# A change to a kernel

A Trainium2 kernel in raw Bass. Each change is traced through the code before it is run; then its result is given, and at the end why.

## The inputs

From the reference program:

~~~python
D_MODEL = 1024
BATCH = 1
SEQ = 256
DEPTH = 2
N_EVEN = (DEPTH + 1) // 2
N_ODD = DEPTH // 2
NORM_EPS = 1e-6
SSD_HEAD_DIM = 64
SSD_HEADS = 16
SSD_GROUPS = 2
SSD_HEADS_PER_GROUP = SSD_HEADS // SSD_GROUPS
SSD_STATE = 128
SSD_CHUNK = 128
CONV_WIDTH = 4
D_SSM = SSD_HEADS * SSD_HEAD_DIM
CONV_DIM = D_SSM + 2 * SSD_GROUPS * SSD_STATE
GLA_HEADS = 4
GLA_KEY_DIM = D_MODEL // 2
GLA_VAL_DIM = D_MODEL
GLA_HEAD_K = GLA_KEY_DIM // GLA_HEADS
GLA_HEAD_V = GLA_VAL_DIM // GLA_HEADS
GLA_GATE_RANK = 16
GLA_GATE_NORM = 16.0
GLA_CHUNK = 64
IN_SIZES = (D_SSM, CONV_DIM, SSD_HEADS, GLA_KEY_DIM, GLA_KEY_DIM, GLA_VAL_DIM, GLA_VAL_DIM, GLA_GATE_RANK)
IN_COLS = sum(IN_SIZES)
MIX_WIDTH = D_SSM + GLA_VAL_DIM
MLA_HEADS = 16
MLA_NOPE = 64
MLA_ROPE = 32
MLA_V = 64
MLA_Q_RANK = 384
MLA_KV_RANK = 256
ROPE_THETA = 10000.0
ATTN_BLOCK = 128
FFN_HIDDEN = -(-(8 * D_MODEL) // (3 * 256)) * 256
N_RET_HEADS = 4
RET_HEAD_DIM = 128
RET_WIDTH = N_RET_HEADS * RET_HEAD_DIM
def setup_inputs(seed=0):
    out = dict(first_inputs(seed))
    for name, value in second_inputs(seed + 1).items():
        if name != "x":
            out[name + "_2"] = value
    return out
def setup_inputs(seed=0):
    import zlib
    import numpy as np
    out = dict(_drawn_inputs(seed))
    spreads = {}
    factors = {'ssd_norm': 3.811,
     'gla_gk_b': 2.731,
     'gla_norm': 6.016,
     'mix_norm_odd': 8.0,
     'q_lora_norm': 8.0,
     'kv_lora_norm': 8.0,
     'q_nope_norm': 8.0,
     'q_rope_norm': 8.0,
     'k_nope_norm': 8.0,
     'k_rope_norm': 8.0,
     'ffn_norm': 2.72,
     'ret_norm_g_2': 31.237,
     'pool_scale_2': 22.693,
     'conv_b_pw1_2': 31.591,
     'conv_b_dw_2': 46.308,
     'conv_ln_g_2': 108.736,
     'conv_ln_b_2': 200.0,
     'conv_b_pw2_2': 200.0,
     'mixer_norm_g_2': 2.877,
     'ffn_norm_g_2': 8.0}
    for name, (base, spread) in spreads.items():
        noise = np.random.default_rng([zlib.crc32(name.encode()), seed]).standard_normal(out[name].shape)
        drawn = base * np.exp(spread * noise) if base else spread * noise
        out[name] = jnp.asarray(drawn.astype(out[name].dtype))
    for name, factor in factors.items():
        out[name] = (out[name] * factor).astype(out[name].dtype)
    return out
~~~

## The kernel

This version passes the check below. Parts that the changes do not touch are left out, as marked.

~~~python
from contextlib import ExitStack
import numpy as np
import concourse.bass as bass
from concourse import mybir
F32 = mybir.dt.float32
F32R = mybir.dt.float32r
I32 = mybir.dt.int32
U32 = mybir.dt.uint32
ALU = mybir.AluOpType
ACT = mybir.ActivationFunctionType
AX = mybir.AxisListType.X
P = 128
# ... lines 13 to 99 left out
    def at(self, name):
        return self.value.get(name, (None, 0))
# ... lines 102 to 112 left out
        self.turn = 0
        self.tenant = {}
        self.kept = set()
        self.spots = spots
    def take(self, name, bank=None, keep=False):
# ... lines 118 to 122 left out
        gone = self.tenant.get(bank)
        self.tenant[bank] = name + ".gone"
        self.spots[name] = bank
# ... lines 126 to 130 left out
        self.arena, self.at = arena, 0
# ... lines 132 to 142 left out
def f32(ap):
    return ap.bitcast(F32)
# ... lines 145 to 153 left out
        self.S = room(1536, 2, 3)
# ... lines 155 to 186 left out
        self.PT = [room(512) for _ in range(2)]
# ... lines 188 to 240 left out
MLA_BLOCKS = [("q", 0, 16, 32, 64), ("q", 0, 8, 64, 0), ("q", 8, 8, 64, 0), ("k", 0, 8, 64, 0), ("k", 8, 8, 64, 0),
              ("v", 0, 8, 64, 0), ("v", 8, 8, 64, 0)]
MLA_ROUNDS = [x for h in range(0, 16, 4) for x in ((0, h, 4), (1, h, 2), (1, h + 2, 2))]
# ... lines 244 to 246 left out
def build(nc, d_x, d_ws, d_cols, d_c0, d_c1, d_c2, d_gkw2, d_poolw, d_rows, d_pos, d_diag, d_out):
    ctx = ExitStack()
    with ctx:
# ... lines 250 to 254 left out
        both = sb("both", [P, SLOTS, 512], F32R)
        ahi, alo = both[:, :, 0:256], both[:, :, 256:512]
# ... lines 257 to 273 left out
        sig, at, last = tally.sig, tally.at, tally.last
        spots = {}
# ... lines 276 to 287 left out
        def col(name, i=0, n=1, parts=P):
            if name == "gains":
                return raw[:, 0, 256 + i:257 + i]
            a = COLS[name][0] + i
            return cols[0:parts, a:a + n]
        def width(n):
            return PLAN[abs(n)][2] * PLAN[abs(n)][4]
        def bank(name):
            return banks[spots.get(name, 0)]
# ... lines 297 to 313 left out
        def sp_program(e):
# ... lines 315 to 323 left out
            for p, n in enumerate(ORDER[3:], 3):
# ... lines 325 to 347 left out
                if old == 0:
                    e.wait_ge(*at("xlo0.7"))
# ... lines 350 to 360 left out
        def pe_program(e):
            ring = Ring(spots)
            def claim(name, b=None, keep=False):
                b, gone = ring.take(name, b, keep)
                if gone:
                    e.wait_ge(*at(gone))
                return banks[b]
# ... lines 368 to 382 left out
            def stationary(key, n, b, done):
                wh, wl = weights(n)
                for i in range(2):
                    for k in range(8):
                        if n == 1 and i == 0 and k in (2, 4, 6):
                            e.wait_ge(*at({2: "lo1.c", 4: "lo1.b", 6: "lo1.d"}[k]))
                        m = mm3(b[:, 256 * i:256 * i + 256], wh[:, k, 128 * i:128 * i + 128],
                                wl[:, k, 128 * i:128 * i + 128], ahi[:, k, :], alo[:, k, :], k == 0, k == 7)
                m.then_inc(*sig(key, done, f"done{n}"))
            def paired(key, n, names, spot, done, mid=None):
                wh, wl = weights(n)
                for i in range(2):
# ... lines 395 to 397 left out
                    for k in range(8):
# ... lines 399 to 401 left out
                        m = e.matmul(b[:, 256:512], wl[:, k, fs], ahi[:, k, :], start=False, stop=k == 7,
                                     skip_group_check=True)
                    m.then_inc(*sig(key, f"{done}.{i}", *([f"done{n}"] if i else [])))
            def moving(key, n, bs, ncols, k0, done=None, first=None, mid=None, at_k=2):
                wh, wl = weights(n)
                kk = PLAN[n][2]
                for k in range(kk):
# ... lines 409 to 412 left out
                    for t in range(2):
                        m = mm3(bs[t][:, 0:ncols], ahi[:, k0 + k, 128 * t:128 * t + 128],
                                alo[:, k0 + k, 128 * t:128 * t + 128], wh[:, k, :], wl[:, k, :],
# ... lines 416 to 419 left out
            def rows_out(key, s, n, bs, slots, ready, first, final, mid=None):
                wh, wl = weights(n)
                for i, (t, c) in enumerate(((0, 0), (1, 0), (0, 1), (1, 1)) if mid else ((0, 0), (0, 1), (1, 0), (1, 1))):
                    if mid and i == 3:
                        mid()
                    for k, slot in enumerate(slots):
                        if i == 0:
                            e.wait_ge(*at(ready[k]))
                        m = mm3(bs[2 * t + c][:, :], ahi[:, slot, 128 * t:128 * t + 128],
                                alo[:, slot, 128 * t:128 * t + 128], wh[:, k, half(c)], wl[:, k, half(c)],
# ... lines 430 to 432 left out
                m.then_inc(*sig(key, f"done{n}", f"sum{s}.11"))
            def turn_half(key, s, c):
                for t in range(2):
                    e.wait_ge(*at(xname(s, t, c)))
                for j in range(4 * c, 4 * c + 4):
                    if j % 2 == 0:
                        b = claim(f"xT{s}.{j // 2}", (j // 2) if s % 2 or not c else j // 2 + 2)
                    for t in range(2):
                        o = 256 * (j % 2) + 128 * t
                        m = tr(b[:, o:o + 128], xt[:, t, 128 * j:128 * j + 128])
                    if j % 2:
                        m.then_inc(*sig(key, f"xT{s}.{j // 2}"))
            def opened(key, n, names, done, s):
                wh, wl = weights(n)
                for k0 in (0, 4):
                    for i in range(2):
# ... lines 449 to 451 left out
                        for k in range(k0, k0 + 4):
# ... lines 453 to 457 left out
                            m = e.matmul(b[:, 256:512], wl[:, k, fs], ahi[:, k, :], start=False, stop=k == 7,
# ... lines 459 to 471 left out
            def ssd_stage():
# ... lines 473 to 477 left out
                bs = [claim(f"xT0.{i}") for i in range(4)]
                for t in range(2):
                    for j in range(8):
                        if j in (0, 3):
                            e.wait_ge(*at(f"xn{t}{j // 3}"))
                        o = 256 * (j % 2) + 128 * t
                        m = tr(bs[j // 2][:, o:o + 128], T.zs[:, t, 128 * j:128 * j + 128])
                        if t and j % 2:
                            m.then_inc(*sig(key, f"xT0.{j // 2}"))
                b = claim("small")
                wh, wl = weights(0)
                for k in range(8):
                    e.wait_ge(*at(f"xlo0.{k}"))
                    m = mm3(b[0:32, 0:256], wh[:, k, :], wl[:, k, :], ahi[:, k, :], alo[:, k, :], k == 0, k == 7)
                m.then_inc(*sig(key, "small", "done0"))
                def turn_xs(t, c):
                    b = claim(f"xs{t}{c}")
                    e.wait_ge(*at("conv2"))
# ... lines 496 to 512 left out
                def outputs(n):
# ... lines 514 to 537 left out
                    ring.kept.discard(spots[f"Y{c}{g}"])
# ... lines 539 to 565 left out
                def head(h, spot=None):
                    vs = slice(256 * h, 256 * h + 256)
                    s_ = T.S[:, h % 2]
                    b = claim(f"o{h}", spot)
                    e.wait_ge(*at(f"S{h}"))
# ... lines 571 to 618 left out
                def turn(j):
# ... lines 620 to 623 left out
                for c in range(4):
# ... lines 625 to 637 left out
                    else:
                        head(3, 5)
                        turn(0)
# ... lines 641 to 653 left out
                turn(1)
                bs = open_out(0)
                ring.over = (0, 1, 2, 3)
                for j in range(8):
# ... lines 658 to 660 left out
                    if j < 6:
                        turn(j + 2)
# ... lines 663 to 684 left out
            def mla_stage():
                key, T = "pe.mla", mla
                ring.over, ring.turn = tuple(range(8)), 6
# ... lines 688 to 695 left out
                def project(bi):
                    kind, h0, nh, d, o0 = MLA_BLOCKS[bi]
# ... lines 698 to 701 left out
                    for t in range(2):
                        b = claim(f"pj{bi}.{t}")
                        for k in range(kk):
# ... lines 705 to 707 left out
                            m = mm3(b[:, :], ahi[:, slot, 128 * t:128 * t + 128], alo[:, slot, 128 * t:128 * t + 128],
                                    wh[:, k, cc:cc + 512], wl[:, k, cc:cc + 512], k == 0, k == kk - 1)
                        fin = t == 1 and (kind == "q" or bi in (4, 6))
# ... lines 711 to 717 stand in the diff
                            for t in range(2):
                                m = tr(b[0:96, 256 * i + 128 * t:256 * i + 128 * t + 128], src[:, t, 2 * hp + i, :])
                        m.then_inc(*sig(key, f"{name}T{hp}"))
# ... lines 721 to 727 stand in the diff
                        m = e.matmul(b[:, nk * h:nk * h + nk], T.qT[0:96, h0 + h, 128 * t:128 * t + 128],
                                     T.kT[0:96, h0 + h, 0:nk], start=True, stop=True)
                    m.then_inc(*sig(key, f"Sm{i}"))
                def turn_p(i):
# ... lines 732 to 735 left out
                    m.then_inc(*sig(key, f"PT{i}"))
                def mix(i):
                    t, h0, nh = MLA_ROUNDS[i]
                    j = i // 3
                    if i % 3 == 0:
                        claim(f"mix{j}", (4, 5, 0, None)[j], keep=True)
                    ob = bank(f"mix{j}")
# ... lines 743 to 749 stand in the diff
                            m = e.matmul(ob[:, 64 * hh:64 * hh + 64], T.PT[i % 2][:, pp:pp + 128],
                                         T.v[:, kt, 64 * (h0 + h):64 * (h0 + h) + 64], start=kt == 0, stop=kt == t)
                    m.then_inc(*sig(key, f"mixm{i}"))
                    if i % 3 == 1 and j:
                        ring.kept.discard(spots[f"mix{j - 1}"])
                    if i == 11:
                        ring.kept.discard(spots["mix3"])
                def turn(j):
                    turn_slots(key, f"at{j}", lambda t, i: T.o[:, t, 128 * (2 * j + i):128 * (2 * j + i) + 128], 2,
                               f"att{j}")
                def out(j, mid=None):
                    rows_out(key, 2, CHUNK["w_o", j], bs, OUT_SLOTS[j], (f"alo{j}.0", f"alo{j}.1"), j == 0, j == 3, mid)
# ... lines 762 to 765 left out
                for hp in range(3):
                    turn_heads(hp)
                for i in range(12):
                    if i == 11:
                        ring.over = (0, 1, 2, 3)
# ... lines 771 to 776 stand in the diff
                        turn_p(i - 2)
                    if 3 <= i < 11:
                        mix(i - 3)
                    if i in (8, 10):
                        turn(i // 2 - 4)
# ... lines 782 to 787 left out
                out(1, lambda: turn(2))
                mix(10)
                mix(11)
                out(2, lambda: turn(3))
                out(3, lambda: turn_half("pe.ffn1", 3, 0))
            def ret_stage():
                key, T = "pe.ret", ret
                ring.over, ring.turn = tuple(range(8)), 6
                def turn_qk(name, src):
                    for hp in range(2):
                        b = claim(f"r{name}t{hp}")
                        e.wait_ge(*at(f"r{name}1"))
                        for i in range(2):
                            for t in range(2):
                                h = 2 * hp + i
                                m = tr(b[:, 256 * i + 128 * t:256 * i + 128 * t + 128],
                                       src[:, t, 128 * h:128 * h + 128])
                        m.then_inc(*sig(key, f"r{name}T{hp}"))
# ... lines 806 to 883 left out
            def conf_stage():
# ... lines 885 to 911 left out
                def turn(t, c, spot):
# ... lines 913 to 960 left out
                for ft in (5, 6, 7):
                    ring.take(f"acc{ft}", 5 + ft % 3)
# ... lines 963 to 967 left out
                taps(7, "tp7.1", 4, slice(128, 256), 10, lambda: turn(0, 0, 3))
                turn(0, 1, 2)
# ... lines 970 to 972 left out
                out_part(0, 1, b0, lambda: turn(1, 0, 1))
                turn(1, 1, 0)
# ... lines 975 to 988 left out
        def act_program(e):
            def hi(n):
# ... lines 991 to 995 left out
                e.activation(split_parts(n)[0], raw_part(n), ACT.Copy).then_inc(*sig("act.hi", f"hi{n}"))
            def run(key, name, out, a, func, **kw):
                e.activation(out, a, func, **kw).then_inc(*sig(key, *([name] if name else [])))
            def own():
                e.wait_ge(*last("act"))
            def squares(key, s, t, c, spot):
                e.wait_ge(*at(xname(s, t, c)))
                i = 2 * t + c
                run(key, f"sq{s}.{t}{c}", banks[spot][:, :], xt[:, t, half(c)], ACT.Square, scale=1.0 / 32.0,
# ... lines 1005 to 1007 left out
            def fill_x(key, s, gname, g0, part=range(4)):
                for i in part:
                    e.wait_ge(*at(f"xT{s}.{i}"))
                    for j in range(2):
                        k = 2 * i + j
                        run(key, f"xhi{s}.{k}", ahi[:, k, :], bank(f"xT{s}.{i}")[:, 256 * j:256 * j + 256], ACT.Copy,
                            scale=col(gname, g0 + k))
            def opening(key, s, gname, g0, n):
                squares(key, s, 0, 0, 4)
                squares(key, s, 1, 0, 6)
                fill_x(key, s, gname, g0, (0, 1))
                hi(n)
                squares(key, s, 0, 1, 5)
                fill_x(key, s, gname, g0, (2, 3))
                squares(key, s, 1, 1, 7)
            def fill(key, turned, slots, names, gains, free=None):
# ... lines 1024 to 1026 left out
                for j, slot in enumerate(slots):
                    kw = {} if gains[j] is None else {"scale": gains[j]}
                    run(key, names[j], ahi[:, slot, :], bank(turned)[:, 256 * j:256 * j + 256], ACT.Copy, **kw)
            def ssd_stage():
                key, T = "act.ssd", ssd
                e.dma_start(ident, d_c0[:, 0:128]).then_inc(*sig("act.ident", "in.ident", by=16))
                for t in range(2):
                    squares(key, 0, t, 0, 2 * t)
                for t in range(2):
                    e.wait_ge(*at(f"r0.{t}"))
                    run(key, f"xn{t}0", T.zs[:, t, 0:384], xt[:, t, 0:384], ACT.Copy, scale=st[:, 4 + t:5 + t])
                e.wait_ge(*at("raw0"))
                fill_x(key, 0, "gains", 0)
                e.wait_ge(*at("raw1"))
                e.activation(whi[:, 1, 1024:2048], raw[:, 1, 1024:2048], ACT.Copy).then_inc(*sig("act.hi", "hi1.b"))
                e.wait_ge(*at("in.cols"))
                hi(2)
                def exps(n):
                    e.wait_ge(*at(f"d{n}"))
                    run(key, f"e{n}", T.M[:, n % 3, :], T.M[:, n % 3, :], ACT.Exp)
                def pv_copy(g):
                    e.wait_ge(*at(f"pvm{g}"))
                    run(key, f"pv{g}", T.pv[:, g, :], bank(f"pv{g}")[:, :], ACT.Copy)
# ... lines 1050 to 1058 left out
                for j in range(6):
# ... lines 1060 to 1064 left out
                    run(key, None, T.xbc[:, 2 * j:2 * j + 2, 3:259], cut(b[:, :], 2), ACT.Copy)
                    for i in range(2):
                        ft = 2 * j + i
                        run(key, f"acc{ft}", T.acc[:, ft, :], b[:, 256 * i:256 * i + 256], ACT.Identity,
                            scale=col("conv_w", 36 + ft), bias=col("conv_b", ft))
                    tally.value[f"cv{j}.gone"] = at(f"acc{2 * j + 1}")
                    if j == 1:
                        e.wait_ge(*at("nabs"))
                        run(key, "u", T.u, T.nabs, ACT.Exp)
                        run(key, "ea", T.ea[:, 0:16], col("a_log", 0, 16), ACT.Exp)
                    if j == 2:
# ... lines 1076 to 1078 left out
                        for h in range(4):
                            run(key, f"X{h}", T.X[:, 256 * h:256 * h + 256],
                                bank(f"gk{h // 2}")[:, 256 * (h % 2):256 * (h % 2) + 256], ACT.Identity,
                                bias=col("gk_b", h))
# ... lines 1083 to 1091 left out
                for i, dst in enumerate((T.k, T.k, T.q, T.q)):
                    hi(9 + i)
                    e.wait_ge(*at(f"kq{i}"))
                    run(key, f"kq{i}.gone", dst[:, half(i % 2)], bank(f"kq{i}")[:, :], ACT.Copy)
# ... lines 1096 to 1100 left out
                    else:
                        for c in range(2):
                            e.wait_ge(*at(f"xsT{i - 2}{c}"))
                            run(key, f"xs{i - 2}{c}.gone", T.xs[:, i - 2, half(c)], bank(f"xs{i - 2}{c}")[:, :],
                                ACT.Copy)
                    if i == 3:
                        e.wait_ge(*at("btT"))
                        run(key, "bt", T.bt[:, :, :], cut(bank("bt")[:, 0:256], 2), ACT.Copy)
                        tally.value["bt.gone"] = at("bt")
                for c in range(2):
                    hi(13 + 2 * c)
                    if c == 0:
                        e.wait_ge(*at("cum"))
                        run(key, "g1", T.U, T.X, ACT.Exp, scale=1.0 / 16)
                    else:
                        exps(1)
                        e.wait_ge(*at("Uend"))
                        run(key, "g3", T.U, T.U, ACT.Exp, scale=1.0 / 16)
                        run(key, "g2", T.X, T.X, ACT.Exp, scale=-1.0 / 16)
# ... lines 1120 to 1127 left out
                def turn(j):
                    slots = [(8 + 2 * j) % 12, (9 + 2 * j) % 12]
                    gains = [col("gla_norm", i) if j < 4 else col("ssd_norm", 2 * (j - 4) + i) for i in range(2)]
# ... lines 1131 to 1172 left out
            def ffn_stage(f):
# ... lines 1174 to 1179 left out
                for j in range(12):
                    if j < 11:
# ... lines 1182 to 1201 left out
                        for i in range(2):
                            run(key, f"f{f}.hhi{j}.{i}", ahi[:, 8 + (2 * j + i) % 4, :],
                                ffn.hh[:, j % 2, 256 * i:256 * i + 256], ACT.Copy)
# ... lines 1205 to 1214 left out
            def mla_stage():
# ... lines 1216 to 1222 left out
                for t in range(2):
                    e.wait_ge(*at(f"r2.{t}"))
                    run(key, f"dq0.{t}.gone", T.cq[:, t, 0:384], bank(f"dq0.{t}")[:, 0:384], ACT.Copy,
                        scale=st[:, 4 + t:5 + t])
                fill(key, "cqT.0", [8, 9], ["cqhi0", "cqhi1"], [col("q_lora", 0), col("q_lora", 1)])
                fill(key, "cqT.1", [10], ["cqhi2"], [col("q_lora", 2)])
# ... lines 1229 to 1232 left out
                for t in range(2):
                    run(key, f"dq1.{t}.gone", T.cq[:, t, 384:672], bank(f"dq1.{t}")[:, 0:288], ACT.Copy,
                        scale=st[:, 4 + t:5 + t])
# ... lines 1236 to 1240 left out
                def values(bi):
                    for t in range(2):
                        e.wait_ge(*at(f"pjm{bi}.{t}"))
                        run(key, f"pj{bi}.{t}.gone", T.v[:, t, 512 * bi - 2560:512 * bi - 2048], bank(f"pj{bi}.{t}")[:, :],
                            ACT.Copy, scale=st[:, 10 + t:11 + t])
                    tally.value[f"mla.v{bi - 5}"] = at(f"pj{bi}.1.gone")
                for bi in range(5):
                    for t in range(2):
# ... lines 1249 to 1257 left out
                        run(key, f"hsq{i}", T.sqb[t], bank(f"pj{bi}.{t}")[:, :], ACT.Square, scale=st[:, a:a + 1])
                        if 0 < i < 9:
                            root(key, i - 1)
                    if bi == 0:
                        fill(key, "kvT.0", [11, 0], ["kvhi0", "kvhi1"], [col("kv_lora", 0), col("kv_lora", 1)])
                run(key, None, T.stats[:, 127:128], eps, ACT.Exp)
                def turn_heads(hp):
                    e.wait_ge(*at(f"qT{hp}"))
                    run(key, f"qh{hp}", T.qT[0:96, 2 * hp:2 * hp + 2, :], cut(bank(f"qt{hp}")[0:96, :], 2), ACT.Copy,
                        scale=col("qfull", 0, 1, 96))
                    tally.value[f"qt{hp}.gone"] = at(f"qh{hp}")
                def attend(i):
                    t, h0, nh = MLA_ROUNDS[i]
                    nk = 128 * (t + 1)
                    S = T.Sb[i % 3]
                    e.wait_ge(*at(f"m{i}"))
                    for h in range(nh):
                        c = 16 * t + h0 + h
# ... lines 1276 to 1286 stand in the diff
                    turn_heads(hp)
                hi(CHUNK["w_o", 0])
                def turn(j):
                    fill(key, f"at{j}.0", OUT_SLOTS[j], [f"ahi{j}.0", f"ahi{j}.1"], [None, None])
                for i in range(12):
# ... lines 1292 to 1300 left out
                    if i in (8, 10):
                        turn(i // 2 - 4)
# ... lines 1303 to 1307 left out
                turn(2)
                hi(CHUNK["w_o", 3] + 1)
                turn(3)
            def root(key, i):
                bi, (kind, h0, nh, d, o0) = i // 2, MLA_BLOCKS[i // 2]
                a = 16 * i if i < 2 else 32 + 8 * (i - 2)
                e.wait_ge(*at(f"red{i}"))
                run(key, f"root{i}", mla.stats[:, a:a + nh], mla.stats[:, a:a + nh], ACT.Sqrt, scale=1.0 / d, bias=eps)
            def ret_stage():
                key, T = "act.ret", ret
                opening(key, 4, "mixer_norm_g", 0, CHUNK["ret_w_in", 1])
                for i, dst in enumerate((T.q, T.k, T.v, T.u, T.g)):
# ... lines 1320 to 1325 left out
                    if i == 3:
                        for hp in range(2):
                            e.wait_ge(*at(f"rkT{hp}"))
                            run(key, f"rkh{hp}", T.kT[:, 2 * hp:2 * hp + 2, :], cut(bank(f"rkt{hp}")[:, :], 2), ACT.Copy)
                            tally.value[f"rkt{hp}.gone"] = at(f"rkh{hp}")
                    if i:
                        hi(n + 3)
                    if i == 4:
                        tally.value["ru"] = at("rp3.1.gone")
                        for j in range(2):
                            e.wait_ge(*at(f"pom{j}"))
                            run(key, f"yT{j}", T.yT[:, 2 * j:2 * j + 2, :], cut(bank(f"po{j}")[:, :], 2), ACT.Copy)
                            tally.value[f"po{j}.gone"] = at(f"yT{j}")
                        for j in range(2):
                            fill(key, f"pw.{j}", [8 + 2 * j, 9 + 2 * j], [f"phi{2 * j}", f"phi{2 * j + 1}"],
                                 [col("pool_scale", 2 * j), col("pool_scale", 2 * j + 1)])
                    e.wait_ge(*at(f"rpm{i}"))
                    for t in range(2):
                        if i == 0:
                            e.wait_ge(*at(f"r4.{t}"))
                        run(key, f"rp{i}.{t}.gone", dst[:, t, :], bank(f"rp{i}.{t}")[:, :],
                            ACT.Silu if i == 4 else ACT.Copy, scale=st[:, 4 + t:5 + t])
# ... lines 1348 to 1350 left out
                    if i == 2:
                        for hp in range(2):
                            e.wait_ge(*at(f"rqT{hp}"))
                            run(key, f"rqh{hp}", T.qT[:, 2 * hp:2 * hp + 2, :], cut(bank(f"rqt{hp}")[:, :], 2), ACT.Copy)
                            tally.value[f"rqt{hp}.gone"] = at(f"rqh{hp}")
                    if i == 3:
                        e.wait_ge(*at("rstm"))
                        run(key, "sta", T.sta, bank("rst")[:, :], ACT.Copy)
# ... lines 1359 to 1363 left out
                for j in range(2):
                    fill(key, f"roT.{j}", [4 + 2 * j, 5 + 2 * j], [f"rhi{2 * j}", f"rhi{2 * j + 1}"],
                         [col("ret_norm", 2 * j), col("ret_norm", 2 * j + 1)])
                hi(CHUNK["mix_w_out", 2] + 2)
            def conf_stage():
                key, T = "act.conf", conf
                def rounded(t, a, b):
                    for k in range(a, b):
                        e.wait_ge(*at(f"xT6.{t}{k // 2}"))
                        run(key, f"xhi6.{k}.{t}", ahi[:, k, 128 * t:128 * t + 128],
                            bank(f"xT6.{t}{k // 2}")[:, 128 * (k % 2):128 * (k % 2) + 128], ACT.Copy,
                            scale=col("mixer_norm_g", 8 + k))
# ... lines 1376 to 1381 left out
                def products(ft, a, b):
                    for i in range(a, min(b, ON_POOL[ft])):
                        w = 1 + ON_DVE[ft] + i
                        if i == 0:
                            if ft >= 3:
                                e.wait_ge(*at(f"part.gone{ft - 3}"))
                            run(key, f"part{ft}", T.part[:, ft % 3, :], T.up[:, ft, w:w + 256], ACT.Copy,
                                scale=col("w_dw", 8 * w + ft))
# ... lines 1390 to 1392 left out
                        run(key, f"prod{made[0]}", T.prod[:, made[0] % NX, :], T.up[:, ft, w:w + 256], ACT.Copy,
                            scale=col("w_dw", 8 * w + ft))
# ... lines 1395 to 1405 left out
                def first_tap(ft):
                    e.wait_ge(*at(f"up{ft}"))
                    e.wait_ge(*at(f"acc{ft - 3}.gone" if ft >= 3 else "sq6.11"))
                    run(key, f"tap0.{ft}", bank(f"acc{ft}")[:, 0:256], T.up[:, ft, 0:256], ACT.Identity,
                        scale=col("w_dw", ft), bias=col("b_dw", ft))
# ... lines 1411 to 1424 left out
                def turn(t):
                    s = slice(128 * t, 128 * t + 128)
                    for ft in range(8):
                        e.wait_ge(*at(f"ctm{t}{ft // 4}"))
                        run(key, f"cz{ft}.{t}", T.cv[:, ft, s], bank(f"ct{t}{ft // 4}")[:, 128 * (ft % 4):128 * (ft % 4) + 128],
                            ACT.Silu, scale=col("ln_g", ft), bias=col("ln_b", ft))
                        if ft:
                            e.wait_ge(*at(f"cz{ft - 1}.{t}"))
                            run(key, f"chi{ft - 1}.{t}", ahi[:, ft - 1, s], T.cv[:, ft - 1, s], ACT.Copy)
# ... lines 1434 to 1436 left out
                    run(key, f"chi7.{t}", ahi[:, 7, s], T.cv[:, 7, s], ACT.Copy)
                e.wait_ge(*at("nb0"))
                run(key, "dn01", T.dn[:, 0, half(1)], bank("ln01")[:, :], ACT.Identity, scale=T.mv[:, 1:2], bias=st[:, 132:133])
                tally.value["ln01.gone"] = at("dn01")
                turn(0)
                turn(1)
# ... lines 1443 to 1453 left out
            for t, c in ((0, 0), (0, 1), (1, 1)):
                e.wait_ge(*at(f"xg{t}{c}"))
                e.wait_ge(*at(f"r8.{t}"))
                run("act.end", f"end.{t}{c}", final_x[:, t, half(c)], final_x[:, t, half(c)], ACT.Copy, scale=st[:, 4 + t:5 + t])
        def dve_program(e):
            def own():
                e.wait_ge(*last("dve"))
            def lo(n, a=0, b=None):
# ... lines 1462 to 1466 left out
                e.tensor_tensor(l[:, a:b], raw_part(n)[:, a:b], f32(h[:, a:b]), ALU.subtract).then_inc(
# ... lines 1468 to 1475 left out
            def stt(key, names, out, a, s, b, op0, op1):
                e.scalar_tensor_tensor(out=out, in0=a, scalar=s, in1=b, op0=op0, op1=op1).then_inc(*sig(key, *names))
# ... lines 1478 to 1481 left out
            def sum_squares(key, s, t):
                e.wait_ge(*at(f"sq{s}.{t}1"))
                stt(key, [f"ss{s}.{t}"], st[:, 4 + t:5 + t], st[:, 2 * t:2 * t + 1], EPS, st[:, 2 * t + 1:2 * t + 2], ALU.add,
                    ALU.add)
# ... lines 1486 to 1492 stand in the diff
            def fill(key, turned, slots, his, los, gains):
# ... lines 1494 to 1500 stand in the diff
                        stt(key, names, alo[:, slot, :], src, gains[j], f32(ahi[:, slot, :]), ALU.mult, ALU.subtract)
            def gained(t, c):
                e.wait_ge(*at(f"x8.{t}{c}"))
# ... lines 1504 to 1509 left out
            def opening(key, s, gname, g0, n):
# ... lines 1511 to 1513 left out
                fill_x(key, s, gname, g0, range(4))
                residual(key, s - 1, 1, (1,))
                lo(n, *((0, 1024) if s % 2 else ()))
                fill_x(key, s, gname, g0, range(4, 8))
# ... lines 1518 to 1521 left out
            def ssd_stage():
# ... lines 1523 to 1528 left out
                                           in1=xt[:, t, 512:1024], op0=ALU.mult, op1=ALU.mult,
                                           accum_out=st[:, i:i + 1]).then_inc(*sig(key, f"sq0.{t}1"))
                    e.wait_ge(*at(f"sq0.{t}0"))
                    sum_squares(key, 0, t)
                for t in range(2):
                    e.wait_ge(*at(f"r0.{t}"))
                    ts(key, [f"xn{t}1"], T.zs[:, t, 384:1024], xt[:, t, 384:1024], st[:, 4 + t:5 + t], ALU.mult)
                fill_x(key, 0, "gains", 0)
                e.wait_ge(*at("hi1.b"))
                for a, x in ((1024, "lo1.b"), (1536, "lo1.d")):
                    tt(key, [x], wlo[:, 1, a:a + 512], raw[:, 1, a:a + 512], f32(whi[:, 1, a:a + 512]), ALU.subtract)
                e.wait_ge(*at("in.cols"))
                lo(2)
                e.wait_ge(*at("in.c0"))
                e.wait_ge(*at("small"))
                copy(key, ["gl", "small.gone"], T.glT[0:32, :], bank("small")[0:32, 0:256])
                def conv(j):
                    for w in range(3):
                        for ft in (2 * j, 2 * j + 1):
                            e.wait_ge(*at(f"cvd{ft}" if w else f"acc{ft}"))
                            stt(key, ["conv", f"cvd{ft}"], T.acc[:, ft, :], T.xbc[:, ft, w:w + 256],
                                col("conv_w", 12 * w + ft), T.acc[:, ft, :], ALU.mult, ALU.add)
                def decays(n):
# ... lines 1552 to 1556 left out
                    for i in range(4):
                        h = 16 * c + 8 * g + 4 * hh + i
                        ts(key, [f"d{n}", f"dec{n}.gone"], T.M[:, n % 3, 128 * i:128 * i + 128],
                           bank(f"dec{n}")[:, 128 * i:128 * i + 128], T.acol[:, h:h + 1], ALU.subtract, 0.0, ALU.min)
# ... lines 1561 to 1589 left out
                def states(h):
                    s_ = T.S[:, h % 2]
# ... lines 1592 to 1597 left out
                    stt(key, [f"stB{h}.gone"], s_[:, 1, :], s_[:, 0, :], T.dec[:, 4 * h + 1:4 * h + 2],
                        bank(f"stB{h}")[:, 0:256], ALU.mult, ALU.add)
                    own()
                    stt(key, [f"S{h}", f"stA{h}.gone"], s_[:, 2, :], s_[:, 1, :], T.dec[:, 4 * h + 2:4 * h + 3],
                        bank(f"stA{h}")[:, 256:512], ALU.mult, ALU.add)
                def head(h):
# ... lines 1604 to 1606 left out
                    for t in range(2):
                        i = 12 + 2 * h + t
                        stt(key, [f"yg{h}", f"o{h}.gone"], T.gs[:, t, vs], bank(f"o{h}")[:, 256 * t:256 * t + 256],
                            st[:, i:i + 1], T.gs[:, t, vs], ALU.mult, ALU.mult)
                for j in range(6):
                    lo(3 + j)
                    conv(j)
                    if j == 0:
                        e.wait_ge(*at("glT"))
                        for t in range(2):
                            tt(key, ["glT.gone"], T.dtr[:, 16 * t:16 * t + 16], bank("glT")[:, 32 * t + 16:32 * t + 32],
                               col("dt_bias", 0, 16), ALU.add)
# ... lines 1619 to 1730 left out
                def turn(j):
                    slots = [(8 + 2 * j) % 12, (9 + 2 * j) % 12]
                    gains = [col("gla_norm", i) if j < 4 else col("ssd_norm", 2 * (j - 4) + i) for i in range(2)]
# ... lines 1734 to 1813 left out
            def mla_stage():
# ... lines 1815 to 1820 left out
                for i, (tab, a) in enumerate(((T.cos, 0), (T.sin, 16), (T.cos, 16), (T.sin, 0))):
                    tt(key, ["tabs"], T.tabs[4 + i], tab, bc(col("k_rope_norm", a, 16), [P, 2, 16], 1), ALU.mult)
                tt(key, [], T.cosq[:, :, 0:16], T.cos, bc(col("q_rope_norm", 0, 16), [P, 2, 16], 1), ALU.mult)
                tt(key, [], T.cosq[:, :, 16:32], T.cos, bc(col("q_rope_norm", 16, 16), [P, 2, 16], 1), ALU.mult)
                stt(key, [], T.sinq[:, :, 0:16], T.sin, -1.0, bc(col("q_rope_norm", 16, 16), [P, 2, 16], 1), ALU.mult, ALU.mult)
                tt(key, [], T.sinq[:, :, 16:32], T.sin, bc(col("q_rope_norm", 0, 16), [P, 2, 16], 1), ALU.mult)
                fill(key, "cqT.0", [8, 9], ["cqhi0", "cqhi1"], ["cqlo0", "cqlo1"], [col("q_lora", 0), col("q_lora", 1)])
                fill(key, "cqT.1", [10], ["cqhi2"], ["cqlo2"], [col("q_lora", 2)])
# ... lines 1829 to 1835 left out
                def turn_up(i):
                    e.wait_ge(*at(f"root{i}"))
                    if i < 8:
                        recip(key, [], scales(i))
                def finish(i):
                    bi, t = i // 2, i % 2
                    kind, h0, nh, d, o0 = MLA_BLOCKS[bi]
                    dst = (T.qt if kind == "q" else T.kf)[:, t, h0:h0 + nh, o0:o0 + d]
                    names = {0: ["qrope0"], 1: ["qrope1"], 7: ["heads0"], 9: ["heads1"]}.get(i, [])
                    a = (8 if kind == "q" else 10) + t
                    own()
                    stt(key, [f"pj{bi}.{t}.gone"] + names, dst, cut(bank(f"pj{bi}.{t}")[:, :], nh), st[:, a:a + 1],
                        bc(scales(i), [P, nh, d], 2), ALU.mult, ALU.mult)
                for bi in range(5):
                    for t in range(2):
                        i = 2 * bi + t
                        if i >= 2:
                            turn_up(i - 2)
# ... lines 1854 to 1856 left out
                        if i >= 2:
                            finish(i - 2)
                    if bi == 0:
                        fill(key, "kvT.0", [11, 0], ["kvhi0", "kvhi1"], ["kvlo0", "kvlo1"],
                             [col("kv_lora", 0), col("kv_lora", 1)])
                def turn_heads(hp):
                    e.wait_ge(*at(f"kT{hp}"))
                    ts(key, [f"kh{hp}", f"kt{hp}.gone"], T.kT[0:96, 2 * hp:2 * hp + 2, :], cut(bank(f"kt{hp}")[0:96, :], 2),
                       col("kfull", 0, 1, 96), ALU.mult, sc, ALU.mult)
                def attend(i):
                    t, h0, nh = MLA_ROUNDS[i]
                    nk = 128 * (t + 1)
                    S = T.Sb[i % 3]
                    m = mx[:, 16 * t + h0:16 * t + h0 + nh]
                    e.wait_ge(*at(f"Sm{i}"))
                    if i >= 3:
                        e.wait_ge(*at(f"PT{i - 3}"))
                    tt(key, [f"S{i}.gone"], cut(S, nh), cut(bank(f"S{i}")[:, :], nh),
                       bc(T.maskadd[:, 256 - nk:256], [P, nh, nk], 1), ALU.add)
# ... lines 1876 to 1882 stand in the diff
                        for c in range(2):
                            copy(key, [f"cp{i}.{c}"] + ([f"P{i}.gone"] if c else []), T.PT[1][:, 256 * c:256 * c + 256],
                                 bank(f"P{i}")[:, 256 * c:256 * c + 256])
                def mix(j):
# ... lines 1887 to 1889 left out
                    own()
                    tt(key, [f"mix{j}.gone", f"att{j}"],
                       T.o[:, :, 256 * j:256 * j + 256].rearrange("p t (h d) -> p t h d", h=4),
# ... lines 1893 to 1902 stand in the diff
                    attend(i)
                    if i in HEADS_AT:
                        turn_heads(HEADS_AT[i])
# ... lines 1906 to 1909 left out
                    if i in (8, 10):
                        turn(i // 2 - 4)
# ... lines 1912 to 1915 left out
                turn(2)
                mix(3)
                lo(CHUNK["w_o", 3] + 1)
                turn(3)
            def ret_stage():
# ... lines 1921 to 1924 left out
                def angles(off, dst, name):
# ... lines 1926 to 1931 left out
                    ts(key, [], T.kk, T.kk, 12582912.0, ALU.subtract)
                    own()
                    stt(key, [], fl, T.kk, -p1, T.ang, ALU.mult, ALU.add)
                    own()
                    stt(key, [], fl, T.kk, -p2, fl, ALU.mult, ALU.add)
                    own()
                    stt(key, [], fl, T.kk, -p3, fl, ALU.mult, ALU.add)
# ... lines 1939 to 1942 left out
                def rotate(src, rot, t, name):
# ... lines 1944 to 1951 left out
                    tt(key, [], r4[:, :, 0:64], r4[:, :, 0:64], tmp4, ALU.subtract)
# ... lines 1953 to 1967 left out
                def outputs():
# ... lines 1969 to 1979 left out
                    for j in range(2):
                        fill(key, f"pw.{j}", [8 + 2 * j, 9 + 2 * j], [f"phi{2 * j}", f"phi{2 * j + 1}"],
                             [f"plo{2 * j}", f"plo{2 * j + 1}"], [col("pool_scale", 2 * j), col("pool_scale", 2 * j + 1)])
# ... lines 1983 to 2373 left out
    for name, key in (("qfull", "q_nope_norm"), ("kfull", "k_nope_norm")):
# ... lines 2375 to 2410 left out
~~~

## The check

Each version is built for the chip and then run in the instruction-level simulator with its race detector on. The run must end, and the outputs must be finite and agree with the reference within bounds. A version can fail by a data race, a semaphore race, a deadlock, NaN or inf, wrong values, a read of memory that it has not written, or a refusal by the build. The simulator fills memory that was never written with NaN and refuses most reads of bytes that still belong to an earlier tile.

## Change 1, to the kernel above

~~~diff
--- before.py
+++ after.py
@@ -711,7 +711,7 @@
                         m.then_inc(*sig(key, f"pjm{bi}.{t}", *([f"done{n}"] if fin else [])))
                 def turn_heads(hp):
                     for name, src in (("q", T.qt), ("k", T.kf)):
-                        b = claim(f"{name}t{hp}")
+                        b = claim(f"{name}t{hp}", spots["qt0"] if (name, hp) == ("k", 2) else None)
                         e.wait_ge(*at("heads.rope" if name == "q" else "k.rope"))
                         e.wait_ge(*at(f"heads{hp // 4}"))
                         for i in range(2):
@@ -721,7 +721,7 @@
                 def attend(i):
                     t, h0, nh = MLA_ROUNDS[i]
                     nk = 128 * (t + 1)
-                    b = claim(f"S{i}")
+                    b = claim(f"S{i}", None if i else spots["kt0"])
                     e.wait_ge(*at(f"qh{(h0 + nh - 1) // 2}"))
                     e.wait_ge(*at(f"kh{(h0 + nh - 1) // 2}"))
                     for h in range(nh):
@@ -743,7 +743,7 @@
                     e.wait_ge(*at(f"mla.v{h0 // 8}"))
                     for h in range(nh):
                         if h % (nh // 2) == 0:
-                            e.wait_ge(*at(f"cp{i}.{h // (nh // 2)}" if i % 2 else f"cp{i}"))
+                            e.wait_ge(*at(f"cp{i}.{h // (nh // 2)}" if i % 2 and i != 7 else f"cp{i}"))
                         hh = 4 * t + (h0 + h) % 4
                         for kt in range(t + 1):
                             pp = 128 * (h * (t + 1) + kt)
@@ -771,6 +771,7 @@
                     attend(i)
                     if i == 0:
                         project(6)
+                        ring.turn += 2
                     if i in HEADS_AT:
                         turn_heads(HEADS_AT[i])
                     if i >= 2:
@@ -1276,11 +1277,11 @@
                         run(key, f"exp{i}", S[:, nk * h:nk * h + nk], S[:, nk * h:nk * h + nk], ACT.Exp,
                             bias=mx[:, c:c + 1], accum_out=sums[:, c:c + 1])
                 def turn_p(i):
-                    if i % 2 == 0:
+                    if i % 2 == 0 or i == 7:
                         e.wait_ge(*at(f"PT{i}"))
                         if i >= 2:
                             e.wait_ge(*at(f"mixm{i - 2}"))
-                        run(key, f"cp{i}", T.PT[0], bank(f"P{i}")[:, :], ACT.Copy)
+                        run(key, f"cp{i}", T.PT[i % 2], bank(f"P{i}")[:, :], ACT.Copy)
                         tally.value[f"P{i}.gone"] = at(f"cp{i}")
                 values(5)
                 for hp in range(3):
@@ -1486,7 +1487,7 @@
             def fill_x(key, s, gname, g0, part=range(8)):
                 for k in part:
                     i, j = k // 2, k % 2
-                    e.wait_ge(*at(f"xhi{s}.{2 * i + 1}"))
+                    e.wait_ge(*at(f"xhi{s}.{k}"))
                     stt(key, [f"xlo{s}.{k}"] + ([f"xT{s}.{i}.gone"] if j else []), alo[:, k, :],
                         bank(f"xT{s}.{i}")[:, 256 * j:256 * j + 256], col(gname, g0 + k), f32(ahi[:, k, :]), ALU.mult,
                         ALU.subtract)
@@ -1494,7 +1495,7 @@
                 for j, slot in enumerate(slots):
                     names = [los[j]] + ([turned + ".gone"] if j == len(slots) - 1 else [])
                     src = bank(turned)[:, 256 * j:256 * j + 256]
-                    e.wait_ge(*at(his[-1]))
+                    e.wait_ge(*at(his[j]))
                     if gains[j] is None:
                         tt(key, names, alo[:, slot, :], src, f32(ahi[:, slot, :]), ALU.subtract)
                     else:
@@ -1876,7 +1877,7 @@
                     own()
                     e.tensor_reduce(m, cut(S, nh), AX, ALU.max, negate=True).then_inc(*sig(key, f"m{i}"))
                 def turn_p(i):
-                    if i % 2:
+                    if i % 2 and i != 7:
                         e.wait_ge(*at(f"PT{i}"))
                         if i >= 2:
                             e.wait_ge(*at(f"mixm{i - 2}"))
@@ -1893,10 +1894,13 @@
                        bank(f"mix{j}")[:, :].rearrange("p (t h d) -> p t h d", t=2, h=4),
                        bc(s, [P, 2, 4, 64], 3), ALU.mult)
                 for hp in range(3):
-                    if hp < 2:
-                        turn_up(8 + hp)
-                        finish(8 + hp)
+                    if hp == 0:
+                        turn_up(8)
+                        finish(8)
                     turn_heads(hp)
+                    if hp == 1:
+                        turn_up(9)
+                        finish(9)
                 def turn(j):
                     fill(key, f"at{j}.0", OUT_SLOTS[j], [f"ahi{j}.0", f"ahi{j}.1"], [f"alo{j}.0", f"alo{j}.1"], [None, None])
                 for i in range(12):
~~~

### Trace

1. The diff, hunk by hunk.
- PE `turn_heads`: `kt2` is claimed on the bank of `qt0`.
- PE `attend`: `S0` is claimed on the bank of `kt0`.
- PE `mix`: for i = 7 the wait becomes `cp7` instead of `cp7.0` and `cp7.1`.
- PE round loop: `ring.turn += 2` after `project(6)`.
- ACT `turn_p`: also handles i = 7; the destination is `T.PT[i % 2]`.
- DVE `fill_x`: the wait goes from `xhi{s}.{2 * i + 1}` to `xhi{s}.{k}`; touches banks `xT{s}.{i}`, `ahi`, `alo`.
- DVE `fill`: the wait goes from `his[-1]` to `his[j]`; touches `bank(turned)`.
- DVE `turn_p`: skips i = 7.
- DVE opening loop of MLA: `turn_up(9)`, `finish(9)` move behind `turn_heads(1)`.

2. `fill_x`, the ACT side. For each i it waits on `xT{s}.{i}`, then issues two activations:
`run(key, f"xhi{s}.{k}", ahi[:, k, :], bank(f"xT{s}.{i}")[:, 256 * j:256 * j + 256], ACT.Copy, ...)` with k = 2i + j.
For s = 0, i = 0:
- k = 0 reads bank `xT0.0`, columns 0:256, and signals `xhi0.0`.
- k = 1 reads the same bank, columns 256:512, and signals `xhi0.1`.
No wait stands between the two. All 128 partitions are read, so all four quadrants. The bank is used as 512 fp32 columns (`banks[spot][:, :]` against `half(c)`), which is 2 KiB a partition, one hardware bank.

3. `fill_x`, the DVE side. For k it reads `bank(f"xT{s}.{i}")[:, 256 * j:256 * j + 256]` and `f32(ahi[:, k, :])`.
- Before: k = 0 and k = 1 both waited on `xhi0.1`; k = 6 and k = 7 on `xhi0.7`. DVE touched a bank only after ACT's second and last read of it had completed.
- After: k = 0 waits on `xhi0.0`, k = 1 on `xhi0.1`, k = 2 on `xhi0.2`, k = 6 on `xhi0.6`, k = 7 on `xhi0.7`.
Is the SBUF dependency still met? `ahi[:, k, :]` is written by the activation that signals `xhi{s}.{k}`, and that is the name now waited on. The values of `alo` have their proper source.

4. Can DVE at k = 0 be in bank `xT0.0` while ACT at k = 1 is? The wait on `xhi0.0` passes when ACT's first read completes. ACT's second read, columns 256:512, is next in its queue and waits for nothing from DVE. DVE's `stt` then reads columns 0:256 of the same bank. In `ssd_stage` the DVE lines just before are the two `ts` that signal `xn{t}1`; the PE transposes that fill the bank wait on those (`xn{t}{j // 3}` at j = 3), so DVE is already standing at the wait when `xhi0.0` arrives. The call `fill_x(key, 0, "gains", 0)` follows directly, with no other wait. Nothing orders the two reads, and they start at nearly the same moment.
The Trainium skill, page "PSUM — Partial Sum Buffer", states that two different engines on one bank and quadrant at once raise a collision error, a ScalarE read against a VectorE read included, also on disjoint columns, and that colliding readers mostly get wrong data. It asks for guarding by bank, not by address. The old wait on the odd index was that guard. This is a bank conflict, and it recurs at k = 2, 4, 6 on banks `xT0.1` to `xT0.3`, and in every `opening`. At odd k the wait is unchanged.

5. `fill`. ACT's loop `for j, slot in enumerate(slots)` reads `bank(turned)[:, 256 * j:256 * j + 256]` back to back. For `cqT.0`, slots [8, 9]: DVE at j = 0 now waits on `cqhi0` only and reads columns 0:256 while ACT's j = 1 read of columns 256:512 is unordered with it. The same holds for `kvT.0`, `at{j}.0` and `pw.{j}`. For `cqT.1`, with one slot, `his[0]` equals `his[-1]`. The `.gone` name is on the last j, whose wait is as before, so PE's reuse of the bank stays behind both readers. Same fault as step 4, met later.

6. `kt2` on the bank of `qt0`. `take` returns the tenant's name, and `claim` does `e.wait_ge(*at(gone))`. `qt0.gone` is set to `at("qh0")`, the ACT copy that is the only printed reader of `qt0`. `qh0` needs only `qT0`, signalled earlier on PE, so no cycle forms. This holds if `qt0` is still the tenant: four claims (`kt0`, `qt1`, `kt1`, `qt2`) lie between in a ring of eight; the lines of `take` that choose the bank are left out.

7. `S0` on the bank of `kt0`. The wait is on `kt0.gone`, signalled with `kh0` by DVE's `ts` in `turn_heads(0)`. Round 0 is (0, 0, 4), nk = 128, four heads, 512 columns; it waits on `qh1` and `kh1`. The overwrite is behind `kt0.gone`.

8. `ring.turn += 2`. Two claims now name their bank; two turns are added, so later claims would land where they did if a named claim does not advance the ring. Those lines are left out. Whichever bank comes up, `claim` waits on its tenant's `.gone`.

9. Round 7 moved to ACT. `MLA_ROUNDS[7]` is (1, 8, 2): nh = 2, nk = 256, 512 columns. ACT waits on `PT7` and `mixm5`, then writes `T.PT[1]`; `mixm5` is the last earlier reader of `T.PT[1]`, and it was itself behind DVE's `cp5.0`, `cp5.1`. `P7.gone` is set to `at("cp7")`. PE `mix(7)` waits on `cp7` at h = 0 and h = 1. DVE skips 7; its next write, i = 9, waits on `mixm7`. For even i, `i % 2` = 0 gives `T.PT[0]` as before. Whether ACT calls `turn_p` for odd i lies in lines left out. On the printed lines the handover is closed by `mixm5` and `cp7`.

10. The moved `finish(9)`. It signals `heads1` and `pj4.1.gone`. PE `turn_heads(hp)` waits on `heads{hp // 4}`, so hp = 0, 1, 2 need `heads0` from `finish(7)`, issued earlier. `finish(9)` writes `T.kf[:, 1, 8:16, 0:64]`, read from hp = 4 on, behind `heads1`. A cycle needs a claim up to `kt1` to wait on `pj4.1.gone`, since DVE now waits on `kT1` before `finish(9)`. The bank numbers depend on left-out lines of `take`; the two named claims steer `kt2` and `S0`, the turn adjustment only later claims, and all of these come after `kt1`. This stays a possible hang, in the MLA stage, not shown by printed lines.

11. Weighing. The unordered ACT and DVE reads of one PSUM bank in `fill_x` are present on every schedule and are met in the first stage, at k = 0 on `xT0.0`, well before any MLA hunk. `fill` repeats it. The hang of step 10 is only possible and comes later. The SBUF data dependencies hold, so the doubt is whether read against read on disjoint columns is reported; the check counts bank conflicts as data races. The forecast is a failure by PSUM bank conflict.

Verdict before the run: it fails with a data race (chance of passing: 10 in 100).

### Result

The version failed with a data race.

~~~text
PsumBankConflict: PSUM bank conflict (core 0): DVE READ(pb0) and the earlier Activation READ(pb0) both use PSUM bank 0, partitions 0-31, and nothing orders them: the earlier instruction is Activation instruction #7 and engine DVE is only synchronized with Activation instructions through #6.
Prior Instruction I-10988 : ACT Activation out=[dt.float32r@both_set+512:[[6144, 128], [1, 256]]] in=[dt.float32@pb0_set+256:[[512, 128], [1, 256]], 0, dt.float32@raw_set+257:[[6144, 128], [1, 1]], 0] func=ActivationFunctionType.Copy  update:S[s_act_ssd]++1
Current Instruction I-8354 : DVE TensorScalarPtr wait:S[s_act_ssd]>=5 out=[dt.float32r@both_set+256:[[6144, 128], [1, 256]]] in=[dt.float32@pb0_set:[[512, 128], [1, 256]], dt.float32@raw_set+256:[[6144, 128], [1, 1]], dt.float32@both_set:[[6144, 128], [1, 256]]] op0=AluOpType.mult reverse0=False op1=AluOpType.subtract reverse1=False apply_transpose=False is_tensor_scalar_addr=False is_scalar_tensor_tensor=True is_tensor_tensor_scan=False negate_second_output=False  update:S[s_dve_ssd]++1
~~~

## Trying a fix

Step 4 found this fault: Activation #7 is `xhi0.1`, reading `pb0_set+256` into `both_set+512`; DVE's wait for `s_act_ssd>=5` is `xhi0.0`, synchronizing only through #6. Step 5 found the same slip in `fill`. Both waits must cover ACT's last read of the bank.

~~~diff
--- before.py
+++ after.py
@@ -1488,5 +1488,5 @@
                 for k in part:
                     i, j = k // 2, k % 2
-                    e.wait_ge(*at(f"xhi{s}.{k}"))
+                    e.wait_ge(*at(f"xhi{s}.{2 * i + 1}"))
                     stt(key, [f"xlo{s}.{k}"] + ([f"xT{s}.{i}.gone"] if j else []), alo[:, k, :],
                         bank(f"xT{s}.{i}")[:, 256 * j:256 * j + 256], col(gname, g0 + k), f32(ahi[:, k, :]), ALU.mult,
@@ -1496,5 +1496,5 @@
                     names = [los[j]] + ([turned + ".gone"] if j == len(slots) - 1 else [])
                     src = bank(turned)[:, 256 * j:256 * j + 256]
-                    e.wait_ge(*at(his[j]))
+                    e.wait_ge(*at(his[-1]))
                     if gains[j] is None:
                         tt(key, names, alo[:, slot, :], src, f32(ahi[:, slot, :]), ALU.subtract)
~~~

Each DVE read in `fill_x` and `fill` now follows ACT's last read of that bank, so the reported pair is ordered and its repeats too. No wait turns back from ACT to these DVE reads. The remaining risk is what the first fault hid: `finish(9)` behind `kT1`, the named banks of `kt2` and `S0`, and round 7 on ACT. Counting likely ring turns, `pj4.1` comes up only at the eighth later claim, after `kt1`, so a pass is likely. Chance of passing: 84 in 100.

The patched version passed the check.

The simulator run confirms that the restored waits clear the conflict and that the MLA hunks pass with them; it was not run on a chip. The patch cures the fault. It gives up the earlier DVE start in `fill_x` and `fill`, two hunks of the change. The wait in `fill` was not tested alone. The forecast's "Counting likely ring turns" rested on left-out lines of `take`.

## Why change 1 failed

The rule, from the Trainium skill, page "PSUM — Partial Sum Buffer": two engines may not be on one bank and quadrant at once, read against read and disjoint columns included. In the passing kernel the wait on the odd index protected these lines in `fill_x`, as `his[-1]` did in `fill`: DVE entered the bank only after ACT's last read of it.

A chip would be harmed where the two reads overlap in time: by that page a collision gives status 1004 and mostly wrong reads (not run).

The trace in hindsight. Step 4 decided it. One supporting claim in it is false: PE signals `xT0.0` at t = 1, j = 1, before it waits on `xn11` at t = 1, j = 3. The code therefore does not ensure that DVE already stands at the wait when `xhi0.0` arrives, nor that the two reads start together. The missing order between them holds regardless. The result settles step 11's doubt: read against read on disjoint columns is reported. The second fault, `his[j]` in step 5, was not reached in the failing run, and the patched version restores `his[-1]`. Steps 6, 7, 8 and 10 rested on left-out lines of `take` (step 7 takes `kt0` to be still the tenant of its bank), step 9 on ACT's left-out round loop. The patched version keeps the MLA hunks as the change made them and passed, so the possible hang of step 10 did not occur in the simulator.

To carry over. When a wait is moved earlier between instructions of two engines that read or write one PSUM bank in the same quadrant, check more than the data dependency: each access of the first engine to that bank and quadrant that the wait no longer covers, on any columns, must still be ordered before or after the waiting engine's access.
